# A change to a kernel

A Trainium2 kernel in Tile. Each change is traced through the code before it is run; then its result is given, and at the end why.

## The inputs

From the reference program:

~~~python
D_MODEL = 2048
BATCH = 1
SEQ = 512
DEPTH = 1
MLA_HEADS = 8
MLA_Q_RANK = 512
MLA_KV_RANK = 256
MLA_NOPE_DIM = 128
MLA_ROPE_DIM = 64
MLA_QK_DIM = MLA_NOPE_DIM + MLA_ROPE_DIM
MLA_V_DIM = 128
MLA_WIDTH = MLA_HEADS * MLA_V_DIM
ROPE_THETA = 10000.0
Q_BLOCK = 128
NEG_INF = -1e30
GLA_HEADS = 4
GLA_VALUE_DIM = D_MODEL // 2
GLA_KEY_DIM = GLA_VALUE_DIM // 2
GLA_HEAD_K = GLA_KEY_DIM // GLA_HEADS
GLA_HEAD_V = GLA_VALUE_DIM // GLA_HEADS
GLA_GATE_RANK = 16
GLA_GATE_TAU = 16.0
GLA_CHUNK = 64
MIX_WIDTH = MLA_WIDTH + GLA_VALUE_DIM
IN_SPLITS = (MLA_Q_RANK, MLA_KV_RANK, MLA_ROPE_DIM,
             GLA_KEY_DIM, GLA_KEY_DIM, GLA_VALUE_DIM, GLA_GATE_RANK, GLA_VALUE_DIM)
IN_COLS = sum(IN_SPLITS)
D_FF = -(-8 * D_MODEL // (3 * 256)) * 256
N_MOD = 6
RMS_EPS = 1e-6
kernel_name = "hybrid_mla_gla_sandwich_adaln_block"
_drawn_inputs = setup_inputs
def setup_inputs(seed: int = 0) -> dict:
    key = jax.random.key(seed)
    ks = jax.random.split(key, 24)
    f32 = jnp.float32
    L = DEPTH
    def nrm(k, shape, scale):
        return jax.random.normal(k, shape, f32) * scale
    def gain(k, shape):
        return 1.0 + 0.02 * jax.random.normal(k, shape, f32)
    offsets = jax.random.randint(ks[2], (BATCH, 1), 0, 4096, dtype=jnp.int32)
    positions = offsets + jnp.arange(SEQ, dtype=jnp.int32)[None, :]
    return {
        'x': nrm(ks[0], (BATCH, SEQ, D_MODEL), 1.0),
        'c': nrm(ks[1], (BATCH, D_MODEL), 1.0),
        'positions': positions,
        'w_ada': nrm(ks[3], (L, D_MODEL, N_MOD * D_MODEL), D_MODEL ** -0.5),
        'b_ada': nrm(ks[4], (L, N_MOD * D_MODEL), 0.01),
        'g_pre_mix': gain(ks[5], (L, D_MODEL)),
        'g_post_mix': gain(ks[6], (L, D_MODEL)),
        'w_in': nrm(ks[7], (L, D_MODEL, IN_COLS), D_MODEL ** -0.5),
        'g_q': gain(ks[8], (L, MLA_Q_RANK)),
        'w_uq': nrm(ks[9], (L, MLA_Q_RANK, MLA_HEADS * MLA_QK_DIM), MLA_Q_RANK ** -0.5),
        'g_kv': gain(ks[10], (L, MLA_KV_RANK)),
        'w_uk': nrm(ks[11], (L, MLA_KV_RANK, MLA_HEADS * MLA_NOPE_DIM), MLA_KV_RANK ** -0.5),
        'w_uv': nrm(ks[12], (L, MLA_KV_RANK, MLA_HEADS * MLA_V_DIM), MLA_KV_RANK ** -0.5),
        'w_gate_up': nrm(ks[13], (L, GLA_GATE_RANK, GLA_KEY_DIM), GLA_GATE_RANK ** -0.5),
        'b_gate': nrm(ks[14], (L, GLA_KEY_DIM), 0.1),
        'g_gla': gain(ks[15], (L, GLA_HEAD_V)),
        'w_out': nrm(ks[16], (L, MIX_WIDTH, D_MODEL), MIX_WIDTH ** -0.5),
        'g_pre_ffn': gain(ks[17], (L, D_MODEL)),
        'g_post_ffn': gain(ks[18], (L, D_MODEL)),
        'w_ffn_gate': nrm(ks[19], (L, D_MODEL, D_FF), D_MODEL ** -0.5),
        'w_ffn_up': nrm(ks[20], (L, D_MODEL, D_FF), D_MODEL ** -0.5),
        'w_ffn_down': nrm(ks[21], (L, D_FF, D_MODEL), D_FF ** -0.5),
    }
def setup_inputs(seed=0):
    import zlib
    import numpy as np
    out = dict(_drawn_inputs(seed))
    spreads = {}
    factors = {'g_pre_mix': 3.062,
     'g_post_mix': 5.035,
     'g_q': 8.0,
     'g_kv': 8.0,
     'g_gla': 16.941,
     'g_pre_ffn': 13.057,
     'g_post_ffn': 21.781}
    for name, (base, spread) in spreads.items():
        noise = np.random.default_rng([zlib.crc32(name.encode()), seed]).standard_normal(out[name].shape)
        drawn = base * np.exp(spread * noise) if base else spread * noise
        out[name] = __import__('jax').numpy.asarray(drawn.astype(out[name].dtype))
    for name, factor in factors.items():
        out[name] = (out[name] * factor).astype(out[name].dtype)
    return out
~~~

## The kernel

This version passes the check below. Parts that the changes do not touch are left out, as marked.

~~~python
import math
from contextlib import ExitStack
import numpy as np
import concourse.bass as bass
import concourse.tile as tile
from concourse import mybir
from concourse._compat import with_exitstack
F32 = mybir.dt.float32
F32R = mybir.dt.float32r
I32 = mybir.dt.int32
AF = mybir.ActivationFunctionType
ALU = mybir.AluOpType
AX = mybir.AxisListType
PSUM = bass.MemoryType.PSUM
DRAM = bass.MemoryType.DRAM
P = 128
S = 512
D = 2048
KT = D // P
DFF = 5632
NFC = DFF // 512
NT = S // P
EPS = 1e-6
MAGIC = 12582912.0
N_T2 = 63
ATT_SCALE = 192.0 ** -0.5
GLA_SCALE = 128.0 ** -0.5
INV2PI = []
_rest = 1.0 / (2.0 * math.pi)
for _ in range(4):
# ... lines 31 to 33 left out
    INV2PI.append(_c)
    _rest -= _c
C_BADA, C_GPRE, C_GPOST, C_GPREF, C_GPOSTF, C_GQ, C_GKV, C_GGLA = 0, 96, 112, 128, 144, 160, 164, 166
N_COLS = 168
K_ID, K_MASK, K_U, K_ONES, K_PQ, K_PD, K_DD, K_FREQ = 0, 128, 256, 384, 512, 640, 768, 896
N_CST = 897
def shape_constants():
    cst = np.zeros((P, N_CST), np.float32)
    i = np.arange(P)
    row, col = i[:, None], i[None, :]
    cst[:, K_ID:K_ID + P] = row == col
    cst[:, K_MASK:K_MASK + P] = np.where(col <= row, 0.0, -1e30)
    cst[:, K_U:K_U + P] = np.where((row <= col) & (row // 64 == col // 64), 1.0 / 16.0, 0.0)
    cst[:, K_ONES:K_ONES + P] = 1.0
    cst[:, K_PQ:K_PQ + P] = row == (col ^ 32)
    cst[:, K_PD:K_PD + P] = (row - 64) == ((col % 64) ^ 32)
    cst[:, K_DD:K_DD + P] = (row - 64) == (col % 64)
    freq = np.array([1.0, 0.7498942017555237, 0.5623413324356079, 0.4216965138912201, 0.3162277638912201, 0.23713736236095428, 0.17782793939113617, 0.1333521455526352, 0.10000000149011612, 0.07498941570520401, 0.05623412877321243, 0.04216964915394783, 0.03162277862429619, 0.0237137358635664, 0.017782794311642647, 0.01333521492779255, 0.009999999776482582, 0.007498942315578461, 0.005623413249850273, 0.0042169648222625256, 0.003162277862429619, 0.0023713738191872835, 0.0017782794311642647, 0.0013335214462131262, 0.0010000000474974513, 0.0007498941849917173, 0.000562341301701963, 0.00042169648804701865, 0.0003162277862429619, 0.0002373713848291114, 0.00017782794020604342, 0.0001333521504420787], np.float32)
    cst[:, K_FREQ] = freq[i % 32]
    sel = np.zeros((P, 2, 4, P), np.float32)
    for b in range(4):
        hit = row == 32 * b + col % 32
        sel[:, 0, b] = hit
        sel[:, 1, b] = np.where(hit, np.where(col % 64 < 32, -1.0, 1.0), 0.0)
    return cst, sel.reshape(P, 1024)
@with_exitstack
def block_kernel(ctx, tc, xT, x, c, pos, w_ada, cols, w_g1, w_kqvr, w_uq, w_uk, w_uv, wg17,
                 w_out, w_fg, w_fu, w_fd, cst, sel, out):
    nc = tc.nc
    ep = ctx.enter_context
    cp = ep(tc.tile_pool(name="cp", bufs=1))
    sp = ep(tc.tile_pool(name="sp", bufs=N_T2))
    wp = ep(tc.tile_pool(name="wp", bufs=4))
    sm = ep(tc.tile_pool(name="sm", bufs=8))
    pp = ep(tc.tile_pool(name="pp", bufs=4, space=PSUM))
    dp = ep(tc.tile_pool(name="dp", bufs=1, space=DRAM))
    V, A, T = nc.vector, nc.scalar, nc.tensor
    dma = nc.sync.dma_start
    uid = [0]
    def nm(s):
        uid[0] += 1
        return f"{s}_{uid[0]}"
    def t2(dt=F32, n=512):
        return sp.tile([P, n], dt, tag="t2k", name=nm("t"))
    def bank(g):
# ... lines 79 to 84 stand in the diff
    dma(out=pc, in_=cols)
    ident = cs[:, K_ID:K_ID + P]
    ones = cs[:, K_ONES:K_ONES + P]
    dmask = cs[:, K_MASK:K_MASK + P]
    U = cs[:, K_U:K_U + P]
    bias = cp.tile([P, 4], F32, name="bias")
    V.memset(bias[:, 0:1], EPS)
# ... lines 92 to 108 stand in the diff
        per = 1024 // ncol if ncol <= 1024 else 1
        parts = []
        for k0 in range(0, nkt, per):
            n = min(per, nkt - k0) * ncol
            r = raw[:, k0 * ncol:k0 * ncol + n]
            hi = wp.tile([P, 1024], F32R, tag="wh", name=nm("hi"), bufs=8)
            lo = wp.tile([P, 1024], F32R, tag="wh", name=nm("lo"), bufs=8)
            A.copy(out=hi[:, :n], in_=r)
            V.tensor_tensor(out=lo[:, :n], in0=r, in1=hi[:, :n], op=ALU.subtract)
            for k in range(min(per, nkt - k0)):
                parts.append((hi[:, k * ncol:(k + 1) * ncol], lo[:, k * ncol:(k + 1) * ncol]))
        return parts
    def split(src, hi, lo):
        V.tensor_copy(out=hi, in_=src)
        V.tensor_tensor(out=lo, in0=src, in1=hi, op=ALU.subtract)
    def mm3(ps, lh, rh, start, stop):
        (a, b), (c_, d_) = lh, rh
        T.matmul(ps, lhsT=a, rhs=c_, start=start, stop=False)
        T.matmul(ps, lhsT=a, rhs=d_, start=False, stop=False)
        T.matmul(ps, lhsT=b, rhs=c_, start=False, stop=stop)
    def cut(pair, a, n):
        return pair[0][:, a:a + n], pair[1][:, a:a + n]
    adac = cp.tile([P, 96], F32, name="adac")
    def ada(j):
        raw = wp.tile([P, 2048], F32, tag="wr", name=nm("wr"))
        dma(out=raw, in_=w_ada[j])
        V.tensor_tensor_reduce(out=raw, in0=raw, in1=cB, scale=1.0, scalar=0.0,
                               op0=ALU.mult, op1=ALU.add, accum_out=adac[:, j:j + 1])
    b1 = cp.tile([P, 32], F32, name="b1")
    V.tensor_scalar(b1[:, 0:16], pc[:, 16:32], 1.0, None, op0=ALU.add)
    V.tensor_scalar(b1[:, 16:32], pc[:, 64:80], 1.0, None, op0=ALU.add)
    scol = cp.tile([P, 32], F32, name="scol")
    shcol = cp.tile([P, 32], F32, name="shcol")
    ggcol = cp.tile([P, 32], F32, name="ggcol")
    def mod_cols(i, j0, n):
        o, s = 48 * i, slice(16 * i + j0, 16 * i + j0 + n)
        g = pc[:, (C_GPRE, C_GPREF)[i] + j0:(C_GPRE, C_GPREF)[i] + j0 + n]
        V.tensor_tensor(out=scol[:, s], in0=adac[:, o + 16 + j0:o + 16 + j0 + n], in1=b1[:, s], op=ALU.add)
        V.tensor_tensor(out=scol[:, s], in0=scol[:, s], in1=g, op=ALU.mult)
        V.tensor_tensor(out=shcol[:, s], in0=adac[:, o + j0:o + j0 + n], in1=pc[:, o + j0:o + j0 + n], op=ALU.add)
    def gate_rows(i):
        o = 48 * i + 32
        s = slice(16 * i, 16 * i + 16)
        gp = (C_GPOST, C_GPOSTF)[i]
        V.tensor_tensor(out=ggcol[:, s], in0=adac[:, o:o + 16], in1=pc[:, o:o + 16], op=ALU.add)
        V.tensor_tensor(out=ggcol[:, s], in0=ggcol[:, s], in1=pc[:, gp:gp + 16], op=ALU.mult)
        rows = []
        for n in range(4):
            ps = bank("B")
            dg = t2()
            for k in range(4):
                V.tensor_scalar(dg[:, k * P:(k + 1) * P], ident, ggcol[:, 16 * i + 4 * n + k:16 * i + 4 * n + k + 1],
                                None, op0=ALU.mult)
            T.matmul(ps, lhsT=ones, rhs=dg, start=True, stop=True)
            r = t2()
# ... lines 164 to 209 stand in the diff
            sq = t2()
# ... lines 211 to 228 stand in the diff
    for b in range(4):
        dma(out=pi[32 * b:32 * b + 32, :], in_=pos[b:b + 1].partition_broadcast(32))
    rt = [t2(F32, P) for _ in range(5)]
    ang, al, tt, fr, acc = rt
    ah = t2(F32R, P)
    V.tensor_copy(out=ang, in_=pi)
    V.tensor_scalar(ang, ang, cs[:, K_FREQ:K_FREQ + 1], None, op0=ALU.mult)
    V.tensor_copy(out=ah, in_=ang)
    V.tensor_tensor(out=al, in0=ang, in1=ah, op=ALU.subtract)
    V.tensor_tensor(out=ang, in0=ang, in1=al, op=ALU.subtract)
    def frac(dst, t):
        V.tensor_scalar(fr, t, MAGIC, None, op0=ALU.add)
        V.scalar_tensor_tensor(out=dst, in0=fr, scalar=-MAGIC, in1=t, op0=ALU.add, op1=ALU.subtract)
    first = True
    for part in (ang, al):
        for ci, cc in enumerate(INV2PI):
            V.tensor_scalar(tt, part, cc, None, op0=ALU.mult)
            frac(tt, tt)
            if ci == 0:
                frac(tt, tt)
                V.tensor_scalar(tt, tt, -1.0, None, op0=ALU.mult)
            if first:
                V.tensor_copy(out=acc, in_=tt)
            else:
                V.tensor_tensor(out=acc, in0=acc, in1=tt, op=ALU.add)
            first = False
    frac(acc, acc)
    V.scalar_tensor_tensor(out=tt, in0=acc, scalar=-1.0, in1=acc, op0=ALU.mult, op1=ALU.max)
    A.activation(al, acc, AF.Sin, scale=6.283185)
    A.activation(ang, tt, AF.Sin, scale=-6.283185, bias=halfpi_b)
    tabs = []
    for which, src in ((0, ang), (1, al)):
        ps = bank("B")
        for b in range(4):
            T.matmul(ps[:, b * P:(b + 1) * P], lhsT=selt[:, which * 512 + b * P:which * 512 + (b + 1) * P],
                     rhs=src, start=True, stop=True)
        t = t2()
        A.copy(out=t, in_=ps)
        tabs.append(t)
    cosT, sinT = tabs
    def rope(dst, raw_ps, swp_ps):
        V.tensor_tensor(out=dst, in0=raw_ps, in1=cosT, op=ALU.mult)
        s = t2()
        V.tensor_tensor(out=s, in0=swp_ps, in1=sinT, op=ALU.mult)
        V.tensor_tensor(out=dst, in0=dst, in1=s, op=ALU.add)
    krope = t2()
    ps1, ps2 = bank("B"), bank("B")
    T.matmul(ps1, lhsT=cs[:, K_DD:K_DD + P], rhs=akr, start=True, stop=True)
    T.matmul(ps2, lhsT=cs[:, K_PD:K_PD + P], rhs=akr, start=True, stop=True)
    rope(krope, ps1, ps2)
# ... lines 279 to 334 stand in the diff
        gpre.append(g)
        e = t2()
        V.scalar_tensor_tensor(out=e, in0=g, scalar=-1.0, in1=g, op0=ALU.mult, op1=ALU.min)
        gexp.append(e)
    for e in gexp:
        A.activation(e, e, AF.Exp)
    for e in gexp:
        A.activation(e, e, AF.Ln, bias=one_b)
    for g, e in zip(gpre, gexp):
        V.scalar_tensor_tensor(out=g, in0=g, scalar=0.0, in1=e, op0=ALU.min, op1=ALU.subtract)
        la.append(g)
    gm = t2(I32)
    for t in range(NT):
        V.tensor_scalar(gm[:, t * P:(t + 1) * P], U, 16.0, None, op0=ALU.mult)
    attz = []
    for i in range(2):
# ... lines 351 to 359 stand in the diff
        last = small(8, "last")
        bcv = bc.rearrange("p (n c) -> p n c", c=64)
        V.tensor_copy(out=last, in_=bcv[:, :, 63])
        A.activation(e1, bc, AF.Exp)
        A.activation(e2, bc, AF.Exp, scale=-1.0)
        V.tensor_tensor(out=e3.rearrange("p (n c) -> p n c", c=64), in0=bcv,
                        in1=last.unsqueeze(2).to_broadcast([P, 8, 64]), op=ALU.subtract)
# ... lines 367 to 375 stand in the diff
            T.matmul(at[:, s], lhsT=e2[:, s], rhs=e1[:, s], start=True, stop=True)
        az = attz[g % 2]
        V.copy_predicated(out=az, mask=gm, data=at)
        kd = bank("B")
        for t in range(NT):
            s = slice(t * P, (t + 1) * P)
# ... lines 382 to 393 stand in the diff
                    if n == 7:
                        continue
                    T.matmul(ds[par][:, (t % 2) * 256:(t % 2) * 256 + 256],
                             lhsT=kdT[64 * par:64 * par + 64, t * P:(t + 1) * P],
                             rhs=vt[t][64 * par:64 * par + 64, vo:vo + 256], start=True, stop=True)
            for n in range(4 * tp, min(4 * tp + 4, 7)):
                d = ds[n % 2][:, ((n // 2) % 2) * 256:((n // 2) % 2) * 256 + 256]
                if n == 0:
                    V.tensor_copy(out=state(1), in_=d)
# ... lines 403 to 410 stand in the diff
                T.matmul(po[b][:, t * P:(t + 1) * P], lhsT=vt[t][:, vs], rhs=az[:, t * P:(t + 1) * P],
                         start=(t == 0), stop=False)
            for n in range(1, 8):
                T.matmul(po[b][:, n * 64:(n + 1) * 64], lhsT=state(n)[:, b * P:(b + 1) * P],
                         rhs=e1[:, n * 64:(n + 1) * 64], start=False, stop=(n == 7))
            sq = t2()
# ... lines 417 to 566 stand in the diff
            for t in range(NT):
                ps = bank("AB"[t % 2])
                for k in range(4):
                    mm3(ps, cut(gu[k], t * P, P), w[k], k == 0, k == 3)
                if c_ == 0:
                    facc[t][n] = t2()
# ... lines 573 to 603 stand in the diff
        raw = wp.tile([P, 2048], F32, tag="wr", name=nm("wr"))
        dma(out=raw, in_=w_fd[NFC - 1, n])
        row = []
        for k in range(4):
            hi, lo = t2(F32R), t2(F32R)
            r = raw[:, k * 512:(k + 1) * 512]
            A.copy(out=hi, in_=r)
            V.tensor_tensor(out=lo, in0=r, in1=hi, op=ALU.subtract)
            row.append((hi, lo))
# ... lines 613 to 636 stand in the diff
    return w.reshape(k // (P * kq), kq, P, n // nc, nc).transpose(3, 0, 2, 1, 4).reshape(
        n // nc, k // (P * kq), P, kq * nc)
def lay_out(i):
    a = {}
    x = np.asarray(i["x"])[0]
    a["xT"] = x.T.reshape(KT, P, S)
    a["x"] = x.reshape(NT, P, D)
    a["c"] = np.asarray(i["c"])
    a["pos"] = np.asarray(i["positions"]).reshape(4, P)
    a["w_ada"] = np.asarray(i["w_ada"])[0].T.reshape(96, P, D)
    colsrc = [i[n] for n in ("b_ada", "g_pre_mix", "g_post_mix", "g_pre_ffn", "g_post_ffn", "g_q", "g_kv", "g_gla")]
    a["cols"] = np.concatenate([np.asarray(v)[0].reshape(-1, P).T for v in colsrc], axis=1)
    w = np.asarray(i["w_in"])[0]
    g1 = np.concatenate([w[:, :768], w[:, 2880:2896], np.zeros((D, 48), w.dtype), w[:, 768:832]], axis=1)
    a["w_g1"] = pieces(g1, 2, 896)[0]
    kqvr = np.concatenate([w[:, 832:2880], w[:, 2896:3920]], axis=1)
    a["w_kqvr"] = pieces(kqvr, 4, 512)
    uq = np.asarray(i["w_uq"])[0].reshape(512, 4, 2, 192)
# ... lines 655 to 665 stand in the diff
    a["cst"], a["sel"] = shape_constants()
    return {k: np.ascontiguousarray(v) for k, v in a.items()}
def kernel(**inputs):
    import concourse.bacc as bacc
    from concourse.bass_utils import run_bass_kernel_spmd
    nc = bacc.Bacc("TRN2", target_bir_lowering=False, num_devices=1)
    arrays = lay_out(inputs)
    args = [nc.dram_tensor(n, v.shape, mybir.dt.from_np(v.dtype), kind="ExternalInput").ap()
            for n, v in arrays.items()]
    args.append(nc.dram_tensor("y", (NT, P, D), F32, kind="ExternalOutput").ap())
    with tile.TileContext(nc) as tc:
        block_kernel(tc, *args)
    r = run_bass_kernel_spmd(nc, [arrays], core_ids=[0])
    return r.results[0]["y"].reshape(1, S, D)
~~~

## The check

Each version is built for the chip and then run in the instruction-level simulator with its race detector on. The run must end, and the outputs must be finite and agree with the reference within bounds. A version can fail by a data race, a semaphore race, a deadlock, NaN or inf, wrong values, a read of memory that it has not written, or a refusal by the build. The simulator fills memory that was never written with NaN and refuses most reads of bytes that still belong to an earlier tile. Tile gives a tile its slot at its first write; tiles of one tag take their slots in the order in which the code first writes them, while other ready work may be reordered; a deadlock over slots is found when the kernel is built. The race detector takes semaphore waits and drains, with what follows from them, as order. Queue order serves between TensorE's matmuls and transposes, except in the row-tile case below; on another engine it does not order a compute instruction's write after an earlier compute instruction's read, whatever the distance. It also counts as data races, when nothing orders them, two engines on one PSUM bank and 32-partition quadrant, reads included; two matmuls from different row tiles of one tiling mode into one bank and quadrant; and two Pool instructions in which different Q7 cores both read or both write the same 16 partitions, the cores being counted from each operand's start partition. A wait on an engine's compute instruction covers its earlier compute instructions. Most reads of SBUF or PSUM bytes last written under another tensor's name are refused, padding included.

## Change 1, to the kernel above

~~~diff
--- before.py
+++ after.py
@@ -79,6 +79,13 @@
         return pp.tile([P, 512], F32, tag="ps" + g, name=nm("ps"), bufs=4)
     def small(n, tag, bufs=8):
         return sm.tile([P, n], F32, tag=tag, name=nm(tag), bufs=bufs)
+    xn = []
+    for k in range(KT):
+        t = t2()
+        dma(out=t, in_=xT[k])
+        xn.append(t)
+    cB = wp.tile([P, D], F32, tag="wr", name="cB")
+    dma(out=cB, in_=c.partition_broadcast(P))
     cs = cp.tile([P, N_CST], F32, name="cs")
     dma(out=cs, in_=cst)
     pc = cp.tile([P, N_COLS], F32, name="pc")
@@ -92,17 +99,10 @@
     V.memset(bias[:, 1:2], math.pi / 2)
     V.memset(bias[:, 2:3], 1.0)
     eps_b, halfpi_b, one_b = bias[:, 0:1], bias[:, 1:2], bias[:, 2:3]
-    cB = wp.tile([P, D], F32, tag="wr", name="cB")
-    dma(out=cB, in_=c.partition_broadcast(P))
     A.activation(cB, cB, AF.Silu)
-    def rsqrt(dst, src, n, tmp):
-        v, y, b = tmp(), tmp(), tmp()
-        V.tensor_scalar(v, src, 1.0 / n, EPS, op0=ALU.mult, op1=ALU.add)
-        A.activation(y, src, AF.Ln, scale=1.0 / n, bias=eps_b)
-        A.activation(y, y, AF.Exp, scale=-0.5)
-        V.scalar_tensor_tensor(out=b, in0=v, scalar=-0.5, in1=y, op0=ALU.mult, op1=ALU.mult)
-        V.tensor_tensor(out=b, in0=b, in1=y, op=ALU.mult)
-        V.scalar_tensor_tensor(out=dst, in0=b, scalar=1.5, in1=y, op0=ALU.add, op1=ALU.mult)
+    def rsqrt(dst, src, n):
+        A.activation(dst, src, AF.Sqrt, scale=1.0 / n, bias=eps_b)
+        V.reciprocal(dst, dst)
     def load_split(src, nkt, ncol):
         raw = wp.tile([P, 2048], F32, tag="wr", name=nm("wr"))
         dma(out=raw[:, :nkt * ncol], in_=src)
@@ -164,46 +164,132 @@
             A.copy(out=r, in_=ps)
             rows.append(r)
         return rows
-    xn = []
-    ps = bank("B")
-    for k in range(KT):
-        t = t2()
-        dma(out=t, in_=xT[k])
+    acc = None
+    for t in xn:
         sq = t2()
         A.activation(sq, t, AF.Square)
-        T.matmul(ps, lhsT=ones, rhs=sq, start=(k == 0), stop=(k == KT - 1))
-        xn.append(t)
+        if acc is None:
+            acc = sq
+        else:
+            V.tensor_tensor(out=acc, in0=acc, in1=sq, op=ALU.add)
+    ps = bank("B")
+    T.matmul(ps, lhsT=ones, rhs=acc, start=True, stop=True)
     rs = t2()
-    rsqrt(rs, ps, D, t2)
-    for t in xn:
-        V.tensor_tensor(out=t, in0=t, in1=rs, op=ALU.mult)
+    rsqrt(rs, ps, D)
     hT = []
-    g1 = [bank("A") for _ in range(4)] + [bank("B") for _ in range(3)]
-    for k in range(KT):
+    def modulate(k):
         ada(16 + k)
         ada(k)
         mod_cols(0, k, 1)
+        V.tensor_tensor(out=xn[k], in0=xn[k], in1=rs, op=ALU.mult)
         h, hi, lo = t2(), t2(F32R), t2(F32R)
         A.activation(hi, xn[k], AF.Identity, scale=scol[:, k:k + 1], bias=shcol[:, k:k + 1])
         A.activation(h, xn[k], AF.Identity, scale=scol[:, k:k + 1], bias=shcol[:, k:k + 1])
         V.tensor_tensor(out=lo, in0=h, in1=hi, op=ALU.subtract)
         hT.append((hi, lo))
-        if k % 2 == 0:
-            w = load_split(w_g1[k // 2], 2, 896)
-        for b in range(7):
-            mm3(g1[b], cut(w[k % 2], b * P, P), hT[k], k == 0, k == KT - 1)
-    cq = [t2() for _ in range(6)]
-    for b in range(6):
-        (A.copy if b % 2 else V.tensor_copy)(out=cq[b], in_=g1[b])
-    akr = t2()
-    A.copy(out=akr, in_=g1[6])
+    def evict(pss):
+        res = []
+        for i, ps in enumerate(pss):
+            t = t2()
+            (A.copy if i % 2 else V.tensor_copy)(out=t, in_=ps)
+            res.append(t)
+        return res
+    def spill(tiles, name):
+        res = []
+        for t in tiles:
+            d = dp.tile([P, 512], F32, name=nm(name))
+            dma(out=d, in_=t)
+            res.append(d)
+        return res
+    def fetch(d):
+        t = t2()
+        dma(out=t, in_=d)
+        return t
+    def g1_sweep(k0, k1, stream):
+        pss = [bank("A") for _ in range(4)] + [bank("B") for _ in range(3)]
+        for k in range(k0, k1):
+            if stream:
+                modulate(k)
+            if k % 2 == 0:
+                w = load_split(w_g1[k // 2], 2, 896)
+            for b in range(7):
+                mm3(pss[b], cut(w[k % 2], b * P, P), hT[k], k == k0, k == k1 - 1)
+        return pss
+    part = evict(g1_sweep(0, 8, True))
+    pss = [bank("A") for _ in range(4)] + [bank("B") for _ in range(4)]
+    for kq in range(4):
+        for half in range(2):
+            w = load_split(w_kqvr[half, kq], 4, 512)
+            if kq < 2:
+                for k in range(2):
+                    modulate(8 + 4 * kq + 2 * half + k)
+            for k in range(4):
+                for b in range(4):
+                    mm3(pss[4 * half + b], cut(w[k], b * P, P), hT[4 * kq + k], kq + k == 0, kq + k == 6)
+    qk = spill(evict(pss), "qk")
+    pss = g1_sweep(8, KT, False)
+    for p_, ps in zip(part, pss):
+        V.tensor_tensor(out=p_, in0=ps, in1=p_, op=ALU.add)
+    cq, akr = part[:6], part[6]
     def ada_rest():
         for j in [64 + i for i in range(16)] + [48 + i for i in range(16)] + [32 + i for i in range(16)]:
+            ada(j)
+            yield
+        mod_cols(1, 0, 16)
+        for j in range(80, 96):
             ada(j)
             yield
         while True:
             yield
     more = ada_rest()
+    vd, rd = [], []
+    def fill_vr():
+        for ci in range(4):
+            pss = [bank("A") for _ in range(4)]
+            for kq in range(4):
+                w = load_split(w_kqvr[2 + ci, kq], 4, 512)
+                for _ in range(3):
+                    next(more)
+                for k in range(4):
+                    for b in range(4):
+                        if ci < 2:
+                            mm3(pss[b], cut(hT[4 * kq + k], b * P, P), w[k], kq + k == 0, kq + k == 6)
+                        else:
+                            mm3(pss[b], cut(w[k], b * P, P), hT[4 * kq + k], kq + k == 0, kq + k == 6)
+                if kq == 3:
+                    if ci < 2:
+                        vd.append(spill(evict(pss), "v"))
+                    else:
+                        for ps in pss:
+                            t = t2()
+                            A.activation(t, ps, AF.Silu)
+                            rd.extend(spill([t], "r"))
+                yield
+    mixd = [None] * 16
+    og = [[None] * 4 for _ in range(NT)]
+    def fill_out():
+        mix = []
+        for n in range(4):
+            pss = [bank("A") for _ in range(4)]
+            for q in range(2):
+                w = load_split(w_out[n, q], 4, 512)
+                for _ in range(2):
+                    next(more)
+                for k in range(4):
+                    if n == 0:
+                        mix.append(split_new(fetch(mixd[4 * q + k])))
+                    for t in range(NT):
+                        mm3(pss[t], cut(mix[4 * q + k], t * P, P), w[k], q + k == 0, q + k == 4)
+                if q == 1:
+                    for t, o in enumerate(evict(pss)):
+                        og[t][n] = o
+                yield
+    def split_new(t):
+        hi, lo = t2(F32R), t2(F32R)
+        split(t, hi, lo)
+        return hi, lo
+    fills = fill_vr()
+    fill = lambda: next(fills, None)
     def lowrank(tiles, n, g0):
         ps = bank("B")
         for i, t in enumerate(tiles):
@@ -211,18 +297,14 @@
             A.activation(sq, t, AF.Square)
             T.matmul(ps, lhsT=ones, rhs=sq, start=(i == 0), stop=(i == len(tiles) - 1))
         r = t2()
-        rsqrt(r, ps, n, t2)
+        rsqrt(r, ps, n)
+        res = []
         for i, t in enumerate(tiles):
             V.scalar_tensor_tensor(out=t, in0=t, scalar=pc[:, g0 + i:g0 + i + 1], in1=r, op0=ALU.mult, op1=ALU.mult)
-    def split_all(tiles):
-        parts = []
-        for t in tiles:
-            hi, lo = t2(F32R), t2(F32R)
-            split(t, hi, lo)
-            parts.append((hi, lo))
-        return parts
-    lowrank(cq[:4], 512, C_GQ)
-    lowrank(cq[4:], 256, C_GKV)
+            res.append(split_new(t))
+        return res
+    ckv = lowrank(cq[4:], 256, C_GKV)
+    cqn = lowrank(cq[:4], 512, C_GQ)
     selt = wp.tile([P, 2048], F32, tag="wr", name="selt")
     dma(out=selt[:, :1024], in_=sel)
     pi = t2(I32, P)
@@ -279,56 +361,92 @@
     a17 = t2()
     V.memset(a17[0:32, :], 1.0)
     V.tensor_copy(out=a17[0:16, :], in_=akr[0:16, :])
-    def feat_group(ci, g):
-        pss = [bank(g) for _ in range(4)]
-        for kq in range(4):
-            w = load_split(w_kqvr[ci, kq], 4, 512)
-            next(more)
-            next(more)
-            for k in range(4):
-                for b in range(4):
-                    mm3(pss[b], cut(w[k], b * P, P), hT[4 * kq + k], kq + k == 0, kq + k == 6)
-        return pss
-    def tok_group(ci, g):
-        pss = [bank(g) for _ in range(4)]
-        for kq in range(4):
-            w = load_split(w_kqvr[ci, kq], 4, 512)
-            next(more)
-            next(more)
-            for k in range(4):
-                for b in range(4):
-                    mm3(pss[b], cut(hT[4 * kq + k], b * P, P), w[k], kq + k == 0, kq + k == 6)
-        return pss
-    def evict(pss):
-        res = []
-        for i, ps in enumerate(pss):
-            t = t2()
-            (A.copy if i % 2 else V.tensor_copy)(out=t, in_=ps)
-            res.append(t)
-        return res
-    qg = evict(feat_group(0, "A"))
-    kg = evict(feat_group(1, "B"))
-    vg = [evict(tok_group(2, "A")), evict(tok_group(3, "B"))]
-    pss = [bank("A") for _ in range(4)] + [bank("B") for _ in range(4)]
-    for kq in range(4):
-        for half in range(2):
-            w = load_split(w_kqvr[4 + half, kq], 4, 512)
-            next(more)
-            next(more)
-            for k in range(4):
-                for b in range(4):
-                    mm3(pss[4 * half + b], cut(w[k], b * P, P), hT[4 * kq + k], kq + k == 0, kq + k == 6)
-    rg = []
-    for ps in pss:
-        t = t2()
-        A.activation(t, ps, AF.Silu)
-        rg.append(t)
-    mod_cols(1, 0, 16)
+    fill()
+    def v_half(half):
+        w = load_split(w_uv[half], 2, 512)
+        pss = [bank("B") for _ in range(4)]
+        for k in range(2):
+            for b in range(4):
+                mm3(pss[b], cut(ckv[k], b * P, P), w[k], k == 0, k == 1)
+        return evict(pss)
+    def mla_proj(p):
+        w = load_split(w_uq[p], 4, 384)
+        pss = [bank("B") for _ in range(3)]
+        for k in range(4):
+            for b in range(3):
+                mm3(pss[b], cut(w[k], b * P, P), cqn[k], k == 0, k == 3)
+        qraw = t2()
+        A.copy(out=qraw, in_=pss[2])
+        qn = evict(pss[:2])
+        sw = bank("B")
+        T.matmul(sw, lhsT=cs[:, K_PQ:K_PQ + P], rhs=qraw, start=True, stop=True)
+        qr = t2()
+        rope(qr, qraw, sw)
+        w = load_split(w_uk[p], 2, 256)
+        pss = [bank("B") for _ in range(2)]
+        for k in range(2):
+            for b in range(2):
+                mm3(pss[b], cut(w[k], b * P, P), ckv[k], k == 0, k == 1)
+        return qn, qr, evict(pss)
+    def scores(pj, h, i):
+        qn, qr, kn = pj
+        hh = h % 2
+        rows = slice(64 * hh, 64 * hh + 64)
+        W = (i + 1) * P
+        qs = slice(i * P, (i + 1) * P)
+        sc = bank("B")
+        T.matmul(sc[:, :W], lhsT=qn[hh][:, qs], rhs=kn[hh][:, :W], start=True, stop=False)
+        T.matmul(sc[:, :W], lhsT=qr[rows, qs], rhs=krope[rows, :W], start=False, stop=True)
+        V.tensor_tensor(out=sc[:, qs], in0=sc[:, qs], in1=dmask, op=ALU.add)
+        mx = small(1, "mx")
+        V.tensor_reduce(out=mx, in_=sc[:, :W], axis=AX.X, op=ALU.max)
+        V.tensor_scalar(mx, mx, -ATT_SCALE, None, op0=ALU.mult)
+        pr = sm.tile([P, 512], F32, tag="pr", name=nm("pr"), bufs=2)
+        sumc = small(1, "sum")
+        A.activation(pr[:, :W], sc[:, :W], AF.Exp, scale=ATT_SCALE, bias=mx, accum_out=sumc)
+        rc = small(1, "rc")
+        V.reciprocal(rc, sumc)
+        V.tensor_scalar(pr[:, :W], pr[:, :W], rc, None, op0=ALU.mult)
+        return pr
+    heads = {}
+    def values(pr, vh, h, i):
+        W = (i + 1) * P
+        qs = slice(i * P, (i + 1) * P)
+        pt = bank("B")
+        for j in range(i + 1):
+            T.transpose(pt[:, j * P:(j + 1) * P], pr[:, j * P:(j + 1) * P], ident)
+        pT = sm.tile([P, 512], F32, tag="pT", name=nm("pT"), bufs=2)
+        A.copy(out=pT[:, :W], in_=pt[:, :W])
+        if i == 0:
+            heads[h] = bank("B")
+        po = heads[h]
+        for j in range(i + 1):
+            T.matmul(po[:, qs], lhsT=vh[j][:, (h % 4) * P:(h % 4 + 1) * P], rhs=pT[:, j * P:(j + 1) * P],
+                     start=(j == 0), stop=(j == i))
+        if i == NT - 1:
+            o = t2()
+            A.copy(out=o, in_=po)
+            mixd[h] = spill([o], "mix")[0]
+    pend = []
+    for p in range(4):
+        if p % 2 == 0:
+            vh = v_half(p // 2)
+        pj = mla_proj(p)
+        for h in (2 * p, 2 * p + 1):
+            for i in range(NT):
+                pr = scores(pj, h, i)
+                pend.append((pr, vh, h, i))
+                if len(pend) > 1:
+                    values(*pend.pop(0))
+                if i % 2 == 1:
+                    fill()
+    values(*pend.pop(0))
+    fill()
     wg = t2()
     dma(out=wg[:17, :], in_=wg17)
     gpre, gexp, la = [], [], []
     for t in range(NT):
-        ps = bank("A")
+        ps = bank("B")
         T.matmul(ps, lhsT=a17[0:17, t * P:(t + 1) * P], rhs=wg[:17, :], start=True, stop=True)
         g = t2()
         A.copy(out=g, in_=ps)
@@ -351,9 +469,13 @@
         z = t2()
         V.memset(z, 0.0)
         attz.append(z)
-    mix = [None] * 16
+    fills = fill_out()
+    vg = []
     def gla_head(g):
-        bc = bank("A")
+        if g % 2 == 0:
+            vg[:] = [fetch(d) for d in vd[g // 2]]
+        q_, k_ = fetch(qk[g]), fetch(qk[4 + g])
+        bc = bank("B")
         for t in range(NT):
             T.matmul(bc[:, t * P:(t + 1) * P], lhsT=la[t][:, g * P:(g + 1) * P], rhs=U, start=True, stop=True)
         e1, e2, e3 = t2(), t2(), t2()
@@ -367,9 +489,9 @@
         A.activation(e3, e3, AF.Exp, scale=-1.0)
         dec = small(8, "dec")
         A.activation(dec, last, AF.Exp)
-        V.scalar_tensor_tensor(out=e1, in0=qg[g], scalar=GLA_SCALE, in1=e1, op0=ALU.mult, op1=ALU.mult)
-        V.tensor_tensor(out=e2, in0=kg[g], in1=e2, op=ALU.mult)
-        V.tensor_tensor(out=e3, in0=kg[g], in1=e3, op=ALU.mult)
+        V.scalar_tensor_tensor(out=e1, in0=q_, scalar=GLA_SCALE, in1=e1, op0=ALU.mult, op1=ALU.mult)
+        V.tensor_tensor(out=e2, in0=k_, in1=e2, op=ALU.mult)
+        V.tensor_tensor(out=e3, in0=k_, in1=e3, op=ALU.mult)
         at = bank("B")
         for t in range(NT):
             s = slice(t * P, (t + 1) * P)
@@ -382,12 +504,13 @@
             T.transpose(kd[:, s], e3[:, s], ident)
         kdT = t2()
         A.copy(out=kdT, in_=kd)
-        vt = vg[g // 2]
+        vt = list(vg)
         vo = (g % 2) * 256
+        yield
         st = [t2() for _ in range(4)]
         state = lambda n: st[(n - 1) // 2][:, ((n - 1) % 2) * 256:((n - 1) % 2) * 256 + 256]
         for tp in range(2):
-            ds = [bank("B"), bank("A")]
+            ds = [bank("B"), bank("B")]
             for t in (2 * tp, 2 * tp + 1):
                 for par in range(2):
                     n = 2 * t + par
@@ -403,8 +526,8 @@
                 else:
                     V.scalar_tensor_tensor(out=state(n + 1), in0=state(n), scalar=dec[:, n:n + 1], in1=d,
                                            op0=ALU.mult, op1=ALU.add)
-        po = [bank("A"), bank("B")]
-        ss = bank("A")
+        po = [bank("B"), bank("B")]
+        ss = bank("B")
         for b in range(2):
             vs = slice(vo + b * P, vo + (b + 1) * P)
             for t in range(NT):
@@ -417,150 +540,79 @@
             A.activation(sq, po[b], AF.Square)
             T.matmul(ss, lhsT=ones, rhs=sq, start=(b == 0), stop=(b == 1))
         r = t2()
-        rsqrt(r, ss, 256, t2)
+        rsqrt(r, ss, 256)
         for b in range(2):
             o = t2()
             V.scalar_tensor_tensor(out=o, in0=po[b], scalar=pc[:, C_GGLA + b:C_GGLA + b + 1], in1=r,
                                    op0=ALU.mult, op1=ALU.mult)
-            V.tensor_tensor(out=o, in0=o, in1=rg[2 * g + b], op=ALU.mult)
-            hi, lo = t2(F32R), t2(F32R)
-            split(o, hi, lo)
-            mix[8 + 2 * g + b] = (hi, lo)
-    def load_flat(src, n):
-        return load_split(src, n // 1024, 1024)
-    def v_half(wv, half):
-        pss = [bank("A") for _ in range(4)]
-        for k in range(2):
-            for b in range(4):
-                mm3(pss[b], cut(ckv[k], b * P, P), cut(wv[k], half * 512, 512), k == 0, k == 1)
-        return evict(pss)
-    def mla_pair(p, vh):
-        w = load_split(w_uq[p], 4, 384)
-        pss = [bank("A") for _ in range(3)]
-        for k in range(4):
-            for b in range(3):
-                mm3(pss[b], cut(w[k], b * P, P), cqn[k], k == 0, k == 3)
-        qn = evict(pss[:2])
-        qr = t2()
-        qraw = t2()
-        A.copy(out=qraw, in_=pss[2])
-        sw = bank("A")
-        T.matmul(sw, lhsT=cs[:, K_PQ:K_PQ + P], rhs=qraw, start=True, stop=True)
-        rope(qr, qraw, sw)
-        w = load_split(w_uk[p], 2, 256)
-        pss = [bank("A") for _ in range(2)]
-        for k in range(2):
-            for b in range(2):
-                mm3(pss[b], cut(w[k], b * P, P), ckv[k], k == 0, k == 1)
-        kn = evict(pss)
-        for hh in range(2):
-            h = 2 * p + hh
-            rows = slice(64 * hh, 64 * hh + 64)
-            po = bank("B")
-            for i in range(NT):
-                W = (i + 1) * P
-                qs = slice(i * P, (i + 1) * P)
-                sc = bank("B")
-                T.matmul(sc[:, :W], lhsT=qn[hh][:, qs], rhs=kn[hh][:, :W], start=True, stop=False)
-                T.matmul(sc[:, :W], lhsT=qr[rows, qs], rhs=krope[rows, :W], start=False, stop=True)
-                V.tensor_tensor(out=sc[:, qs], in0=sc[:, qs], in1=dmask, op=ALU.add)
-                mx = small(1, "mx")
-                V.tensor_reduce(out=mx, in_=sc[:, :W], axis=AX.X, op=ALU.max)
-                V.tensor_scalar(mx, mx, -ATT_SCALE, None, op0=ALU.mult)
-                pr = sm.tile([P, 512], F32, tag="pr", name=nm("pr"), bufs=2)
-                sumc = small(1, "sum")
-                A.activation(pr[:, :W], sc[:, :W], AF.Exp, scale=ATT_SCALE, bias=mx, accum_out=sumc)
-                rc = small(1, "rc")
-                V.reciprocal(rc, sumc)
-                V.tensor_scalar(pr[:, :W], pr[:, :W], rc, None, op0=ALU.mult)
-                pt = bank("B")
-                for j in range(i + 1):
-                    T.transpose(pt[:, j * P:(j + 1) * P], pr[:, j * P:(j + 1) * P], ident)
-                pT = sm.tile([P, 512], F32, tag="pT", name=nm("pT"), bufs=2)
-                A.copy(out=pT[:, :W], in_=pt[:, :W])
-                for j in range(i + 1):
-                    T.matmul(po[:, qs], lhsT=vh[j][:, (h % 4) * P:(h % 4 + 1) * P], rhs=pT[:, j * P:(j + 1) * P],
-                             start=(j == 0), stop=(j == i))
-            hi, lo = t2(F32R), t2(F32R)
-            A.copy(out=hi, in_=po)
-            V.tensor_tensor(out=lo, in0=po, in1=hi, op=ALU.subtract)
-            mix[h] = (hi, lo)
-    ckv = split_all(cq[4:])
-    wv = load_flat(w_uv, 2048)
-    vh = v_half(wv, 0)
-    cqn = split_all(cq[:4])
-    for p in range(4):
-        if p == 2:
-            wv = load_flat(w_uv, 2048)
-            vh = v_half(wv, 1)
-        mla_pair(p, vh)
-        gla_head(p)
+            V.tensor_tensor(out=o, in0=o, in1=fetch(rd[2 * g + b]), op=ALU.mult)
+            mixd[8 + 2 * g + b] = spill([o], "mix")[0]
+    for g in range(4):
+        for _ in gla_head(g):
+            fill()
+        fill()
+    fill()
     ggm = gate_rows(0)
     x1d = [[dp.tile([P, 512], F32, name=f"x1d{t}_{n}") for n in range(4)] for t in range(NT)]
-    order = [14, 15] + list(range(14))
-    og = [[None] * 4 for _ in range(NT)]
     osum = cp.tile([P, 16], F32, name="osum")
-    def o_evict(ps, t, n):
-        sq = t2()
-        A.activation(sq, ps, AF.Square, accum_out=osum[:, 4 * t + n:4 * t + n + 1])
-        og[t][n] = t2()
-        V.tensor_tensor(out=og[t][n], in0=ps, in1=ggm[n], op=ALU.mult)
-    h2 = [[None] * 4 for _ in range(NT)]
+    hT = [(t2(F32R), t2(F32R)) for _ in range(KT)]
     def second_norm(t):
         v = small(1, "v1")
         V.tensor_reduce(out=v, in_=osum[:, 4 * t:4 * t + 4], axis=AX.X, op=ALU.add)
-        r1 = small(1, "r1")
-        rsqrt(r1, v, D, lambda: small(1, "rt", 12))
+        rsqrt(v, v, D)
         xs = small(4, "xs")
         for n in range(4):
             xt = t2()
             dma(out=xt, in_=x[t, :, n * 512:(n + 1) * 512])
-            V.scalar_tensor_tensor(out=og[t][n], in0=og[t][n], scalar=r1, in1=xt, op0=ALU.mult, op1=ALU.add)
+            V.scalar_tensor_tensor(out=og[t][n], in0=og[t][n], scalar=v, in1=xt, op0=ALU.mult, op1=ALU.add)
             dma(out=x1d[t][n], in_=og[t][n])
             A.activation(xt, og[t][n], AF.Square, accum_out=xs[:, n:n + 1])
         v2 = small(1, "v2")
         V.tensor_reduce(out=v2, in_=xs, axis=AX.X, op=ALU.add)
-        r2 = small(1, "r2")
-        rsqrt(r2, v2, D, lambda: small(1, "rt", 12))
+        rsqrt(v2, v2, D)
         for n in range(4):
-            V.tensor_scalar(og[t][n], og[t][n], r2, None, op0=ALU.mult)
-            ps = bank("AB"[n % 2])
+            V.tensor_scalar(og[t][n], og[t][n], v2, None, op0=ALU.mult)
+            ps = bank("B")
             for k in range(4):
                 T.transpose(ps[:, k * P:(k + 1) * P], og[t][n][:, k * P:(k + 1) * P], ident)
-            h2[t][n] = t2()
+            h2 = t2()
             for k in range(4):
                 kk = 4 * n + k
-                A.activation(h2[t][n][:, k * P:(k + 1) * P], ps[:, k * P:(k + 1) * P], AF.Identity,
+                A.activation(h2[:, k * P:(k + 1) * P], ps[:, k * P:(k + 1) * P], AF.Identity,
                              scale=scol[:, 16 + kk:17 + kk], bias=shcol[:, 16 + kk:17 + kk])
-    for n, toks in ((0, (0, 1, 2, 3)), (1, (0, 1, 2, 3)), (2, (0, 1, 2, 3)), (3, (0, 1)), (3, (2, 3))):
-        pss = {t: bank("AB"[(n + toks[0] // 2) % 2]) for t in toks}
-        for q in range(4):
-            w = load_split(w_out[n, q], 4, 512)
             for k in range(4):
-                for t in toks:
-                    mm3(pss[t], cut(mix[order[4 * q + k]], t * P, P), w[k], q + k == 0, q + k == 6)
+                hi, lo = hT[4 * n + k]
+                h, s = h2[:, k * P:(k + 1) * P], slice(t * P, (t + 1) * P)
+                V.tensor_copy(out=hi[:, s], in_=h)
+                V.tensor_tensor(out=lo[:, s], in0=h, in1=hi[:, s], op=ALU.subtract)
+    mix = []
+    for th in range(2):
+        toks = (2 * th, 2 * th + 1)
+        for n in range(4):
+            pss = {t: bank("A") for t in toks}
+            for q in range(2):
+                w = load_split(w_out[n, 2 + q], 4, 512)
+                for k in range(4):
+                    if n + th == 0:
+                        mix.append(split_new(fetch(mixd[8 + 4 * q + k])))
+                    for t in toks:
+                        mm3(pss[t], cut(mix[4 * q + k], t * P, P), w[k], q + k == 0, q + k == 4)
+            for t in toks:
+                o = og[t][n]
+                V.tensor_tensor(out=o, in0=pss[t], in1=o, op=ALU.add)
+                sq = t2()
+                A.activation(sq, o, AF.Square, accum_out=osum[:, 4 * t + n:4 * t + n + 1])
+                V.tensor_tensor(out=o, in0=o, in1=ggm[n], op=ALU.mult)
         for t in toks:
-            o_evict(pss[t], t, n)
-        if n == 3:
-            for t in toks:
-                second_norm(t)
-    hT = []
-    for k in range(KT):
-        hi, lo = t2(F32R), t2(F32R)
-        for t in range(NT):
-            h, s = h2[t][k // 4][:, (k % 4) * P:(k % 4 + 1) * P], slice(t * P, (t + 1) * P)
-            A.copy(out=hi[:, s], in_=h)
-            V.tensor_tensor(out=lo[:, s], in0=h, in1=hi[:, s], op=ALU.subtract)
-        hT.append((hi, lo))
+            second_norm(t)
     facc = [[None] * 4 for _ in range(NT)]
-    def up_group(wsrc, c_, g):
-        pss = [bank(g) for _ in range(4)]
+    def up_group(wsrc, c_, pss, s):
         for kq in range(4):
             w = load_split(wsrc[c_, kq], 4, 512)
             for k in range(4):
+                hh = tuple(v[:, s] for v in hT[4 * kq + k])
                 for b in range(4):
-                    mm3(pss[b], cut(w[k], b * P, P), hT[4 * kq + k], kq + k == 0, kq + k == 6)
-        return pss
+                    mm3(pss[b][:, s], cut(w[k], b * P, P), hh, kq + k == 0, kq + k == 6)
     def down_group(c_, gu):
         for n in range(4):
             w = load_split(w_fd[c_, n], 4, 512)
@@ -573,31 +625,36 @@
                     V.tensor_copy(out=facc[t][n], in_=ps)
                 else:
                     V.tensor_tensor(out=facc[t][n], in0=ps, in1=facc[t][n], op=ALU.add)
-    def gated(pg, pu):
+    def silu_all(pg):
         res = []
-        for b in range(4):
-            s = pg[b]
-            V.tensor_tensor(out=s, in0=pu[b], in1=s, op=ALU.mult)
+        for ps in pg:
+            s = t2()
+            A.activation(s, ps, AF.Silu)
+            res.append(s)
+        return res
+    def gated(sg, pu):
+        res = []
+        for s, ps in zip(sg, pu):
+            V.tensor_tensor(out=s, in0=ps, in1=s, op=ALU.mult)
             hi, lo = t2(F32R), t2(F32R)
             A.copy(out=hi, in_=s)
             V.tensor_tensor(out=lo, in0=s, in1=hi, op=ALU.subtract)
             res.append((hi, lo))
         return res
-    prev = None
-    for c_ in range(NFC):
-        pg = up_group(w_fg, c_, "A")
-        sg = []
-        for b in range(4):
-            s = t2()
-            A.activation(s, pg[b], AF.Silu)
-            sg.append(s)
-        if c_ in (2, 3, 4, 5):
-            for i in range(4):
-                ada(80 + 4 * (c_ - 2) + i)
-        if prev is not None:
-            down_group(c_ - 1, prev)
-        pu = up_group(w_fu, c_, "B")
-        prev = gated(sg, pu)
+    every = slice(0, 512)
+    pg, pu = [bank("A") for _ in range(4)], [bank("B") for _ in range(4)]
+    for s in (slice(0, 256), slice(256, 512)):
+        up_group(w_fg, 0, pg, s)
+        up_group(w_fu, 0, pu, s)
+    gu = gated(silu_all(pg), pu)
+    for c_ in range(1, NFC):
+        pg = [bank("A") for _ in range(4)]
+        up_group(w_fg, c_, pg, every)
+        sg = silu_all(pg)
+        down_group(c_ - 1, gu)
+        pu = [bank("B") for _ in range(4)]
+        up_group(w_fu, c_, pu, every)
+        gu = gated(sg, pu)
     ggf = gate_rows(1)
     wl = []
     for n in range(4):
@@ -613,24 +670,23 @@
         wl.append(row)
     fsum = cp.tile([P, 16], F32, name="fsum")
     for t in range(NT):
+        xt = []
         for n in range(4):
             ps = bank("AB"[t % 2])
             for k in range(4):
-                mm3(ps, cut(prev[k], t * P, P), wl[n][k], k == 0, k == 3)
+                mm3(ps, cut(gu[k], t * P, P), wl[n][k], k == 0, k == 3)
             f = facc[t][n]
             V.tensor_tensor(out=f, in0=ps, in1=f, op=ALU.add)
             sq = t2()
             A.activation(sq, f, AF.Square, accum_out=fsum[:, 4 * t + n:4 * t + n + 1])
+            V.tensor_tensor(out=f, in0=f, in1=ggf[n], op=ALU.mult)
+            xt.append(fetch(x1d[t][n]))
         v = small(1, "v1")
         V.tensor_reduce(out=v, in_=fsum[:, 4 * t:4 * t + 4], axis=AX.X, op=ALU.add)
-        r1 = small(1, "r1")
-        rsqrt(r1, v, D, lambda: small(1, "rt", 12))
+        rsqrt(v, v, D)
         for n in range(4):
             f = facc[t][n]
-            xt = t2()
-            dma(out=xt, in_=x1d[t][n])
-            V.scalar_tensor_tensor(out=f, in0=f, scalar=r1, in1=ggf[n], op0=ALU.mult, op1=ALU.mult)
-            V.tensor_tensor(out=f, in0=f, in1=xt, op=ALU.add)
+            V.scalar_tensor_tensor(out=f, in0=f, scalar=v, in1=xt[n], op0=ALU.mult, op1=ALU.add)
             dma(out=out[t, :, n * 512:(n + 1) * 512], in_=f)
 def pieces(w, kq, nc):
     k, n = w.shape
@@ -655,11 +711,9 @@
     uq = np.concatenate([uq[..., :128].reshape(512, 4, 256), uq[..., 128:].reshape(512, 4, 128)], axis=2)
     a["w_uq"] = pieces(uq.reshape(512, 1536), 4, 384)[:, 0]
     a["w_uk"] = pieces(np.asarray(i["w_uk"])[0], 2, 256)[:, 0]
-    a["w_uv"] = pieces(np.asarray(i["w_uv"])[0], 2, 1024)[0, 0]
+    a["w_uv"] = pieces(np.asarray(i["w_uv"])[0], 2, 512)[:, 0]
     a["wg17"] = np.concatenate([np.asarray(i["w_gate_up"])[0], np.asarray(i["b_gate"])], axis=0)
-    wo = np.asarray(i["w_out"])[0].reshape(16, P, D)
-    order = [14, 15] + list(range(14))
-    a["w_out"] = pieces(wo[order].reshape(D, D), 4, 512)
+    a["w_out"] = pieces(np.asarray(i["w_out"])[0], 4, 512)
     a["w_fg"] = pieces(np.asarray(i["w_ffn_gate"])[0], 4, 512)
     a["w_fu"] = pieces(np.asarray(i["w_ffn_up"])[0], 4, 512)
     a["w_fd"] = pieces(np.asarray(i["w_ffn_down"])[0], 4, 512).transpose(1, 0, 2, 3)
~~~

### Trace

1. The diff, in its order.
- Top: the `xT` loads (16 `t2k` tiles) and `cB` (tag `wr`) move up. `rsqrt` becomes a Sqrt activation plus `V.reciprocal`, with three arguments.
- Front: squares are summed on Vector. `modulate` is streamed, `g1_sweep` runs as halves k 0..7 and 8..15, and q/k are spilled to DRAM.
- `fill_vr`, `fill_out` and `ada_rest`: generators on banks `psA`, tags `wr` and `wh`, and `adac` columns.
- `lowrank` returns splits. MLA becomes `v_half`, `mla_proj`, `scores` and `values` on `psB`, with `pend` one deep.
- GLA: `fetch` of q, k, v, r; all banks `psB`; `mixd` in DRAM.
- Output projection: two halves, `og` partial sums, new `hT` written per token block. FFN: chunk 0 in column halves.
- Tail: four `xt` held per token block. Layout: `w_uv` and `w_out`.

2. `rsqrt`. Every printed call now has three arguments. `rsqrt(v, v, D)` is in place: Scalar writes v, Vector inverts v, and Tile orders the two. sqrt(src/n + eps) inverted is the same quantity as before. The Trainium skill's page "ScalarE: Activation LUTs" gives sqrt a loose budget but measures at most 58 ULP, about 1e-5 or less; harmless.

3. Generator counts. `fill_vr` has 4·4 = 16 units of three `next(more)`, so 48. These run j = 64..79, 48..63, 32..47. Calls to `fill()`: one after `a17`, 8 heads × 2, one at the end; 18 ≥ 16. So `vd`, `rd` and `adac` 32..79 exist before GLA. `fill_out` has 8 units × 2 = 16: the first runs `mod_cols(1, 0, 16)` and `ada(80)`, the last `ada(95)`. Its calls are 4 × 2 + 1 = 9 ≥ 8. `fills` is rebound in the scope that the lambda closes over. `gate_rows(0)` and `gate_rows(1)` thus find their columns written.

4. Front indices. `modulate(8 + 4 * kq + 2 * half + k)` gives 8,9 / 10,11 / 12,13 / 14,15; `hT[8]` is first needed at kq = 2. `g1_sweep(8, KT, False)` starts at k == 8 and stops at 15, loading at even k. The sum `part + ps` completes the 16 contributions. Banks: 4A + 3B, then 4A + 4B after `evict`. Live `t2k`: `hT` 32, `part` 7, eviction 8; 47.

5. DRAM names: does `dp` with bufs=1 share one slot? `name=nm(name)` is unique, and in the passing kernel 16 `x1d{t}_{n}` tiles in the same pool live together, so DRAM tiles with unique names do not share storage here. Each `fetch` reads the tile object that a `spill` wrote, or in the tail an `x1d` tile, which `second_norm` wrote. Chunks: `qk[g]` is q, `qk[4 + g]` is k; ci 0,1 are v by tokens, ci 2,3 are r by features; these match the old groups 0..5.

6. MLA banks. `scores` takes `sc`; `values` takes `pt` and holds `po` from i = 0 to 3. Peak within heads is 3 of 4. `mla_proj` takes 3 banks beside the pending `po`: 4. At p = 2, `v_half(1)` takes 4 banks while head 3's `po` waits for its i = 3 values, which are issued later. Does this lock? `pss[0]`, `pss[1]`, `pss[2]` get slots and `pss[3]` waits at k = 0. The k = 1 products into `pss[0]` depend only on `w[1]` and `ckv[1]`; they are ready work, and so is the copy-out, whose tile is the next `t2k`. That frees a bank for `pss[3]`. No cycle: the code order of first writes of one tag does not hold back the k = 1 products, which are no first writes.

7. MLA `t2k`. `hT` 32, `ckv` 4, `cqn` 8, `cosT` and `sinT` 2, `krope` 1, `a17` 1: 48. At p = 2 old `vh` 4 and new `vh` 4 make 56; `qraw`, `qn` 2, `qr`, `s` and `kn` 2 make at most 63 of 63, and `qraw` and `s` die in `rope`. It fits. `pr` has 2 slots: one pending, one new.

8. GLA. Banks: `bc` then `at`, `kd`; `ds` pairs; `po` 2 and `ss`; at most 4. The two row halves of `kdT` write `ds[0]` and `ds[1]`, separate tiles and so separate banks; a later pair reusing a bank comes after the Vector read that releases it. `t2k`: `la` 4, `gm` 1, `attz` 2, `vg` 4, `mix` 16, `og` up to 16, head temporaries about 12: at most 55.

9. Output projection. Natural `w_out` order: `w_out[n, q]` for q 0,1 meets `mixd[0..7]`, and `2 + q` meets `mixd[8..15]`. Consistent. Count in `second_norm(0)`: `mix` 16, `ggm` 4, `og` 12 for tokens 1..3, `hT` 32: 64, plus `h2`. That exceeds 63 in straight program order. Is it a cycle? `mix` is released by the th = 1 products. Those use `psA`, `wr`, `wh` and `mix`; their banks are emptied by `V.tensor_tensor(out=o, in0=pss[t], in1=o, op=ALU.add)`, which needs no new `t2k` tile. The `sq` after it does wait behind the `hT` tiles, but no th = 1 product waits for that `sq`. So all 8 bank groups can finish ahead, 16 slots return, and the count falls to about 49. It closes by reordering.

10. New `hT`: each hi/lo slice is written for t = 0..3 before the first `up_group`. Chunk 0 reads columns 0:256, then 256:512. The second half's start clears bits over the whole bank, not data (the Trainium skill's "PSUM — Partial Sum Buffer"), and the first half's group is already closed. Right values.

11. FFN `t2k`: `hT` 32, `facc` 16, `gu` 8, `sg` 4: 60. `gated` replaces the freed `gu` with 8 new tiles: 60. Banks: `silu_all` empties A before `down_group` uses A and B.

12. Tail `t2k`: `facc` 16, `gu` 8, `ggf` 4, `wl` 32: 60. At t = 0, `xt` for n = 0..2 makes 63; the `sq` of n = 3 wants a 64th. Is it a cycle? The products of t = 1..3 need only `gu`, `wl` and banks, and `V.tensor_tensor(out=f, in0=ps, in1=f, op=ALU.add)` frees each bank in place. After t = 3's products `wl` and `gu` return 40 slots. No product needs a tile queued behind that `sq`, so it closes as step 9 did.
The arithmetic holds: squares precede the `ggf` product, then f·v + xt.

13. `w_uv`: `pieces(..., 2, 512)[:, 0]` is (2, P, 1024); `load_split(w_uv[half], 2, 512)` matches it. `split_new` and `evict` are defined before the first call that uses them. SBUF pools grow nowhere; `r1`, `r2` and `rt` go.

14. No wrong index, unwritten read or unordered access was found. The riskiest access is the `hT` first write in `second_norm(0)`, 64 tiles against 63 slots; the in-place add into `o` closes it. The tail's fourth `sq` is closed the same way, and `v_half(1)` by its ready k = 1 products and copies. The forecast is a pass; the remaining risk is a build-time slot deadlock if ready work is not taken that far ahead.

Verdict before the run: it passes the check (chance of passing: 75 in 100).

### Result

The version passed the check.

## Why change 1 passed

A near version deadlocked:

~~~text
DeadlockException: Deadlock detected!
Tile ps_293_1605 (needed by I-1609, InstMatmult from kernel.py::126) is waiting for a slot of tag 'psA' of pool 'pp' (bufs=4); all of that tag's slots are held by ps_278_1528, ps_279_1529, ps_280_1530, ps_281_1531.
Tile hi_425_2180 (needed by I-2182, InstTensorCopy from kernel.py::116) is waiting for a slot of tag 'wh' of pool 'wp' (bufs=8); all of that tag's slots are held by hi_291_1601, hi_316_1705, hi_417_2113, hi_419_2117, lo_292_1602, lo_317_1706, lo_418_2114, lo_420_2118.
[cut]
~~~

From that version to this one:

~~~diff
--- before.py
+++ after.py
@@ -365,5 +365,5 @@
     def v_half(half):
         w = load_split(w_uv[half], 2, 512)
-        pss = [bank("A") for _ in range(4)]
+        pss = [bank("B") for _ in range(4)]
         for k in range(2):
             for b in range(4):
~~~

The easiest place to break is the bank tag of `v_half`. The `fill()` just before the head loop issues only the kq = 0 unit of `fill_vr`, whose four `pss` stay open on `psA` until kq == 3, three fills later. `pss = [bank("B") for _ in range(4)]` keeps `v_half` off them.

In the near version `v_half` asked for `psA`. Counting `nm` calls, ps_278..ps_281 are that open group, hi_291 and lo_292 are `v_half`'s weights and ps_293 is its first bank. The tiles of `v_half`'s `evict` come next, before those of the fill's kq = 3 `evict`.

By the stated rule, tiles of one tag are first written in code order. So the fill cannot be copied out before `v_half`'s copies; these need ps_293, which needs a bank the fill holds. That closes the cycle.

The rest of the message fits: hi_417, lo_418, hi_419 and lo_420 count out as the next group's first weights, so all four units of the first group had taken theirs. hi_425 is the next `mla_proj` load. The numbering is recounted from the code; the message names tiles, not the `t2k` link, so that link is likely.

With `psB`, no bank `v_half` needs waits on a later `t2k` tile.

On a chip. No chip run of this version is shown, and a pass in the simulator leaves that open.

The trace in hindsight. The forecast was right. Step 6 decided it: it runs `v_half(1)` on `psB` beside a pending `po` and closes by ready k = 1 products and the next `t2k` copies. Step 3's fill counts also hold: 18 calls for 16 units, then 9 for 8. The gap is that no step asked what the open `psA` group of `fill_vr` would do to a tile requested between fills. Step 5 inferred from the passing `x1d` tiles that DRAM tiles with unique names do not share storage. The pass settles that, and the reordering that steps 9 and 12 rely on for 64 tiles against 63 slots.

To carry over. When a generator leaves accumulation banks open on all of a tag's slots between calls, check that code issued between the calls takes no bank of that tag if its copies share a tile tag with, and come before, the copies that would close the generator's group.
